# A change to a kernel

A Trainium2 kernel in raw Bass. Each change is traced through the code before it is run; then its result is given, and at the end why.

## The inputs

From the reference program:

~~~python
D_MODEL = 1024
BATCH = 1
SEQ = 512
DEPTH = 2
CHUNK = 64
D_MIX = D_MODEL
HEAD_DIM = 64
N_Q_HEADS = 8
N_KV_HEADS = 2
GQA_GROUP = N_Q_HEADS // N_KV_HEADS
D_ATTN = N_Q_HEADS * HEAD_DIM
D_KV = N_KV_HEADS * HEAD_DIM
WINDOW = 128
WINDOW_CHUNKS = WINDOW // CHUNK
ROPE_THETA = 10000.0
D_LRU = D_MIX - D_ATTN
LRU_BLOCKS = 8
LRU_BLOCK_DIM = D_LRU // LRU_BLOCKS
LRU_CONV_WIDTH = 4
LRU_C = 8.0
D_IN_PROJ = D_ATTN + 2 * D_KV + 2 * D_LRU
D_FF = 3 * D_MODEL
FFN_CONV_WIDTH = 3
N_MOD = 6
NORM_EPS = 1e-6
MASK_VALUE = -1e30
kernel_name = "hybrid_swa_sink_rglru_convffn_sandwich_adaln"
~~~

The reference program's inputs, by name, type and shape:

~~~text
x: float32 [1, 512, 1024]
c: float32 [1, 1024]
positions: int32 [1, 512]
ada_w: float32 [2, 1024, 6144]
ada_b: float32 [2, 6144]
mix_pre_g: float32 [2, 1024]
mix_post_g: float32 [2, 1024]
w_in: float32 [2, 1024, 1792]
attn_sinks: float32 [2, 8]
lru_conv_w: float32 [2, 4, 512]
lru_conv_b: float32 [2, 512]
lru_w_a: float32 [2, 8, 64, 64]
lru_b_a: float32 [2, 512]
lru_w_x: float32 [2, 8, 64, 64]
lru_b_x: float32 [2, 512]
lru_lambda: float32 [2, 512]
grp_g_attn: float32 [2, 512]
grp_g_lru: float32 [2, 512]
w_out: float32 [2, 1024, 1024]
ffn_pre_g: float32 [2, 1024]
ffn_post_g: float32 [2, 1024]
ffn_w_up: float32 [2, 1024, 6144]
ffn_conv_w: float32 [2, 3, 6144]
ffn_conv_b: float32 [2, 6144]
ffn_w_down: float32 [2, 3072, 1024]
~~~

## The kernel

This version passes the check below. Parts that the changes do not touch are left out, as marked.

~~~python
import numpy as np
import concourse.bass as bass
from concourse import mybir
from contextlib import ExitStack
P = 128
DEPTH, SEQ, D = 2, 512, 1024
CHUNK, HD, NQ, NKV = 64, 64, 8, 2
D_ATTN, D_LRU = 512, 512
DFF = 3072
EPS = 1e-6
MASK = -1e30
THETA = 10000.0
KT = D // P
AT, LT = D_ATTN // P, D_LRU // P
QT = SEQ // P
PAIRS = DFF // P
GROUPS = PAIRS // KT
PROJ = ["k"] + ["q"] * AT + ["v"] + ["x"] * LT + ["g"] * LT
NPROJ = len(PROJ)
NOUT = KT
GSTEP = 3 * KT
NCH = NPROJ + NOUT + GROUPS * GSTEP
# ... lines 23 to 57 left out
GRP = 6
SLOTS_W = 6
PE_SHIFT = (0, 2, 4, 6)
SLAB = GRP * P
HALF = SEQ // 2
BACK = 2
def build(nc, A):
# ... lines 65 to 67 left out
    with ctx:
# ... lines 69 to 81 left out
        mH = sb("mH", [P, KT, SEQ], fp32r)
        mL = sb("mL", [P, KT, SEQ], fp32r)
# ... lines 84 to 90 left out
        hH = sb("hH", [P, KT, SEQ], fp32r)
        hL = sb("hL", [P, KT, SEQ], fp32r)
# ... lines 93 to 102 left out
        ones = sb("ones", [P, P])
# ... lines 104 to 122 left out
        def bank(b, n=1):
            return ps[:, b * SEQ:(b + n) * SEQ]
# ... lines 125 to 139 left out
        xsq = [Rf[:, 0:4 * HALF], Rf[:, 4 * HALF:8 * HALF]]
# ... lines 141 to 146 left out
        RING = [n for n in range(DEPTH * NCH) if n not in SIDE]
        def ring_next(n, ahead):
            at_ = RING.index(n) + ahead
            return RING[at_] if at_ < len(RING) else None
# ... lines 151 to 170 left out
        def block_pair(n, kt):
            if n < GRP:
                at_ = slice(kt * SLAB + n * P, kt * SLAB + (n + 1) * P)
# ... lines 174 to 199 left out
        w_in = [sem(f"w_in{i}") for i in range(SLOTS_W)]
# ... lines 201 to 222 left out
        x_half, xsq_ready, x_summed = sem("x_half"), sem("xsq_ready"), sem("x_summed")
        x_cols, x_sd, x_rs, x_rb = sem("x_cols"), sem("x_sd"), sem("x_rs"), sem("x_rb")
# ... lines 225 to 249 left out
        def pair_done(l, stage, h, i):
            if h == 0:
                return half_done, halves_before(l, stage) + i + 1
            first = [0, NPROJ, FFN0, NCH - GRP][stage]
# ... lines 254 to 258 left out
        STAT_BANK = [0, 4]
        POST_BANK = [1, 7]
        X_BANK = [6, 7]
        def norm_half(l, k, h):
            return 2 * (2 * l + k) + h + 1
# ... lines 264 to 282 left out
        FIRST_X = PROJ.index("x")
        FIRST_G = NPROJ - LT
# ... lines 285 to 294 left out
        for _g in range(GROUPS):
            for _p in range(GRP // 2 if _g == 0 else 0, KT):
                _n = 2 if _g == 0 and _p < GRP else 1
# ... lines 298 to 302 left out
        assert _u == DEPTH * NMOD * KT, _u
        UNIT0 = 2 * KT - len(PE_SHIFT)
        IN_UNITS = range(2 * KT, 3 * KT)
        LATE_UNITS = range(3 * KT, DEPTH * NMOD * KT)
        def unit_slot(u):
            return u % 2 if u in IN_UNITS else 2 + u % 3
# ... lines 309 to 313 left out
        def _(sp):
# ... lines 315 to 329 left out
            def refill(n):
                if n is None:
                    return
                if n < 2 * GRP:
                    sp.wait_ge(*[(group_kt, 2), (group_kt, 3), (group_kt, 4), (group_kt, 6),
                                 (chunk_done, GRP), (chunk_done, GRP)][slot(n)])
                else:
                    sp.wait_ge(chunk_done, ring_next(n, -SLOTS_W) + 1)
# ... lines 338 to 344 left out
            for n in range(GRP, GRP + 4):
                refill(n)
            sp.wait_ge(ada_used, 9)
            ada_fill(IN_UNITS[0])
            ada_fill(IN_UNITS[1])
            for n in range(GRP + 4, 2 * GRP):
                refill(n)
            for l in range(DEPTH):
                for i in range(NCH):
                    if l == 0 and i < GRP:
                        continue
                    if l * NCH + i not in SIDE:
                        refill(ring_next(l * NCH + i, SLOTS_W))
                    if i in (NPROJ - 1, NCH - KT - 1):
                        first = l * NCH + (NPROJ + NOUT if i == NPROJ - 1 else NCH) - 2
                        sp.wait_ge(chunk_done, l * NCH + i + 1)
                        load(first)
                        load(first + 1)
# ... lines 363 to 372 stand in the diff
                            unit_refill(u, u - 2)
                        sp.wait_ge(o_mm, QT)
                        for u in LATE_UNITS[:3]:
                            ada_fill(u)
# ... lines 377 to 382 left out
            for h in range(2):
                for q in range(2):
                    sp.wait_ge(x_half, 2 * (norm_half(DEPTH - 1, 1, h) - 1) + q + 1)
# ... lines 386 to 389 left out
        def _(pool):
# ... lines 391 to 397 left out
            const(ones[:, :], 1.0)
# ... lines 399 to 406 left out
            def link(ins):
                W.mark(ins)
                pool.wait_ge(pool_self, W.n)
            pool.wait_ge(sin_ready, 2)
            link(GTS(sinT[:, :], sinT[:, :], sign, 0.0, ALU.mult, ALU.add))
            link(GTT(cosT[:, :], cosT[:, :], cosT[:, :], ALU.mult))
# ... lines 413 to 416 left out
            link(GTT(s2, s2, s1, ALU.mult))
            link(GTT(s1, s2, s2, ALU.mult))
            link(GTS(s3, s1, 1.0 / 17, 1.0 / 15, ALU.mult, ALU.add))
            for k in range(13, 0, -2):
                link(GTT(s3, s3, s1, ALU.mult))
                link(GTS(s3, s3, 1.0 / k, 1.0, ALU.add, ALU.mult))
            link(GTT(s3, s3, s2, ALU.mult))
            link(GTS(s1, lam, -0.5, 0.0, ALU.mult, ALU.max))
            link(GTT(s3, s3, s1, ALU.add))
            link(GTS(spl[:, :, :], s3, 8.0, 0.0, ALU.mult, ALU.add))
# ... lines 427 to 429 left out
        def _(act):
# ... lines 431 to 433 left out
            def split_step(n):
                if n is None or n >= DEPTH * NCH:
                    return
                act.wait_ge(*landed(n))
                nc.scalar.activation(high_of(n), raw_of(n), ACT.Copy).then_inc(w_hi, 1)
# ... lines 439 to 448 left out
            def post_root(l, k, h):
                at_ = slice(2 * h, 2 * h + 2)
                if k == 0:
                    act.wait_ge(var_ready, 2 * l + h + 1)
                    nc.scalar.activation(sdp[:, at_], var4[:, at_], ACT.Sqrt).then_inc(post_sd, 1)
                else:
                    act.wait_ge(post_cols, norm_half(l, k, h))
                    nc.scalar.activation(sdp[:, at_], bank(STAT_BANK[h])[:, 0:2], ACT.Sqrt, bias=eps,
                                         scale=1.0 / D).then_inc(post_sd, 1)
            def x_squares(l, k, h, q):
                act.wait_ge(x_half, 2 * (norm_half(l, k, h) - 1) + q + 1)
                nc.scalar.activation(xsq[q].rearrange("p (j t) -> p j t", j=4), x4[:, 4 * q:4 * q + 4, part_of(h)],
                                     ACT.Square).then_inc(xsq_ready, 1)
            def x_root(l, k, h):
                act.wait_ge(x_cols, norm_half(l, k, h))
# ... lines 464 to 473 left out
            nc.scalar.activation(nil[:, :], ones[:, :], ACT.Copy, scale=0.0).then_inc(nil_ready, 1)
# ... lines 475 to 502 left out
            def in_swaps(l, h, i):
# ... lines 504 to 510 left out
                if i == 2:
                    if h == 0:
                        act.wait_ge(v_pad, l + 1)
                    nc.scalar.activation(vT[:, CHUNK + h * HALF:CHUNK + (h + 1) * HALF],
                                         pair_bank(h, i)[:, HALF:2 * HALF], ACT.Copy).then_inc(v_copied, 1)
# ... lines 516 to 520 left out
            for l in range(DEPTH):
                B = l * NCH
                par_l = par[:, l, :]
                def x_bias(j):
                    act.wait_ge(chunk_done, B + FIRST_X + j + 1)
                    nc.scalar.activation(xc[:, j, :], bank(in_bank(FIRST_X + j)), ACT.Identity, bias=pcol(l, "lcb", j),
                                         scale=pcol(l, "lcw", (CONVW - 1) * LT + j)).then_inc(x_base, 1)
                def gate_out(j):
                    act.wait_ge(chunk_done, B + FIRST_G + j + 1)
                    act.wait_ge(gated_ready, l * LT + j + 1)
                    if j < LT - 1:
                        nc.scalar.activation(xc[:, j, :], bank(in_bank(FIRST_G + j)), ACT.Copy).then_inc(g_copied, 1)
# ... lines 533 to 582 left out
                def lru_high(j):
                    act.wait_ge(lru_tmp, lru_no(l, j))
                    nc.scalar.activation(mH[:, AT + j, :], yt(AT + j), ACT.Copy).then_inc(lru_hi, 1)
# ... lines 586 to 733 left out
                U0 = B + FFN0
# ... lines 735 to 740 left out
                split_step(U0)
                x_squares(l, 0, 0, 1)
                split_step(U0 + 1)
                out_evict(1, 2)
                split_step(U0 + 2)
                split_step(U0 + 3)
# ... lines 747 to 755 left out
                split_step(U0 + 4)
                hi_half(l, 0, 0, 6)
                hi_half(l, 0, 0, 7)
                split_step(U0 + 5)
# ... lines 760 to 779 left out
                if l + 1 < DEPTH:
                    act.dma_start(gw[:, :, :], A["gw"][l + 1]).then_inc(gw_in, 16)
                for p in range(3):
                    pair_base(1, p)
                    for c in range(2 * p, 2 * p + 2):
                        if c:
                            split_step(ring_next(U0 + c, SLOTS_W - 1))
                    pair_gelu(1, p)
                    pair_high(1, p)
                for g in range(GROUPS):
                    for c in range(GRP if g == 0 else 0, 2 * KT):
# ... lines 791 to 797 left out
                                                 ACT.Gelu_apprx_tanh).then_inc(f_gelu, 1)
                        act.wait_ge(chunk_done, n + 1)
                        col = g * KT + p + (c % 2) * PAIRS
                        nc.scalar.activation(
# ... lines 802 to 811 stand in the diff
                        split_step(ring_next(B + down_no(g, j), SLOTS_W - 1))
                fetch_sqrt()
                D0 = B + down_no(GROUPS - 1, 0)
                N0 = B + NCH
                act.wait_ge(dn_read, dn_no(l, GROUPS - 1, 0))
                nc.scalar.activation(sum_full, yt(0), ACT.Square)
                split_step(D0 + 5)
                act.wait_ge(dn_read, dn_no(l, GROUPS - 1, 1))
                square(l, 1, 0, yt(1))
                split_step(D0 + 6)
                split_step(D0 + 7)
# ... lines 823 to 832 left out
                split_step(N0)
                down_squares(0, 0)
                split_step(N0 + 1)
# ... lines 836 to 838 left out
                if l == DEPTH - 1:
# ... lines 840 to 844 left out
                split_step(N0 + 2)
                x_squares(l, 1, 0, 0)
                split_step(N0 + 3)
# ... lines 848 to 858 left out
                split_step(N0 + 4)
                hi_half(l, 1, 0, 6)
                hi_half(l, 1, 0, 7)
                split_step(N0 + 5)
# ... lines 863 to 876 left out
                split_step(N0 + 6)
                split_step(N0 + 7)
                in_swaps(l + 1, 1, 2)
        @block.vector
        def _(dve):
            V = Tally(dve_self)
            TT, TS, STT = nc.vector.tensor_tensor, nc.vector.tensor_scalar, nc.vector.scalar_tensor_tensor
            def self_wait():
                dve.wait_ge(dve_self, V.n)
            def link(ins):
                V.mark(ins)
                self_wait()
            def lo_chunk(n):
                if n is None or n >= DEPTH * NCH:
                    return
                dve.wait_ge(w_hi, w_no(n))
                TT(low_of(n), raw_of(n), high_of(n).bitcast(fp32), ALU.subtract).then_inc(w_lo, 1)
# ... lines 894 to 903 left out
            def mod_unit(u):
                seg, kt = divmod(u, KT)
                dve.wait_ge(ada_in[unit_slot(u)], unit_fill(u) * 16)
                dot_unit(ada_slots[unit_slot(u)], seg, kt)
                if kt == KT - 1:
                    dve.wait_ge(ada_used, used)
                    link(TT(mod[:, seg, :], mod[:, seg, :], bias_col(seg), ALU.add))
            def factors(l, which):
# ... lines 912 to 914 left out
                if which % 2 == 0:
                    link(STT(out=fac[:, l, which, :], in0=m, scalar=1.0, in1=g, op0=ALU.add, op1=ALU.mult))
                else:
                    link(TT(fac[:, l, which, :], m, g, ALU.mult))
            def add_square(l, k, s, h):
                dve.wait_ge(sq_ready, add_no(l, k, s))
                TT(sum_of[h], sum_of[h], sqb[add_no(l, k, s) % 2], ALU.add).then_inc(sq_used, 1)
                dve.wait_ge(sq_used, add_no(l, k, s))
            def post_variance(l, h):
                dve.wait_ge(post_cols, norm_half(l, 0, h))
                at_ = slice(2 * h, 2 * h + 2)
                STT(out=var4[:, at_], in0=bank(STAT_BANK[h])[:, 0:2], scalar=1.0 / D, in1=eps_a[:, at_],
                    op0=ALU.mult, op1=ALU.add).then_inc(var_ready, 1)
            def post_recip(l, k, h):
                dve.wait_ge(post_sd, norm_half(l, k, h))
                at_ = slice(2 * h, 2 * h + 2)
                nc.vector.reciprocal(rsp[:, at_], sdp[:, at_]).then_inc(post_rs, 1)
            def x_update(l, k, h, q):
                dve.wait_ge(post_rb, norm_half(l, k, h))
                if k == 0:
                    dve.wait_ge(out_copied, l * KT + 4 * h + 4)
                for j in range(4 * q, 4 * q + 4):
                    V.mark(STT(out=yt(j)[:, part_of(h)], in0=yt(j)[:, part_of(h)], scalar=fac[:, l, 2 * k + 1, j:j + 1],
                               in1=bank(POST_BANK[h])[:, 0:HALF], op0=ALU.mult, op1=ALU.mult))
# ... lines 939 to 948 stand in the diff
                nc.vector.reciprocal(rsx[:, at_], sdx[:, at_]).then_inc(x_rs, 1)
            def tmp_half(l, k, h, j):
                gains = fac[:, l, 2, :] if k == 0 else fac[:, l + 1, 0, :]
                dve.wait_ge(x_rb, norm_half(l, k, h))
                dve.wait_ge(x_half, 2 * (norm_half(l, k, h) - 1) + j // 4 + 1)
                STT(out=yt(j)[:, part_of(h)], in0=xt(j)[:, part_of(h)], scalar=gains[:, j:j + 1],
                    in1=bank(X_BANK[h])[:, 0:HALF], op0=ALU.mult, op1=ALU.mult).then_inc(tmp_ready, 1)
            def lo_half(l, k, h, j):
                bias = mod[:, l * NMOD + 3, :] if k == 0 else mod[:, (l + 1) * NMOD, :]
                dve.wait_ge(hi_ready, h_ready(l, k, h, j))
                STT(out=hL[:, j, part_of(h)], in0=yt(j)[:, part_of(h)], scalar=bias[:, j:j + 1],
                    in1=hi_of(hL)[:, j, part_of(h)], op0=ALU.add, op1=ALU.subtract).then_inc(lo_ready, 1)
            def hi_of(dst):
                return (hH if dst is hL else mH)[:, :, :].bitcast(fp32)
            dve.wait_ge(early_in, 48)
            dve.wait_ge(c_exp, 1)
            link(TS(ctmp, ctmp, 1.0, None, ALU.add))
            link(nc.vector.reciprocal(ctmp, ctmp))
            TT(csil, craw, ctmp, ALU.mult).then_inc(csil_ready, 1)
            ang, turns = R[:, 0, :], R[:, 1, :]
            link(nc.vector.tensor_copy(R[:, 2, :], sq[:, :].bitcast(i32)))
            link(TS(ang, R[:, 2, :], freq, None, ALU.mult))
            for unit in (COARSE, 1.0):
                link(TS(turns, ang, 1.0 / (TWO_PI * unit), ROUND_MAGIC, ALU.mult, ALU.add))
                link(TS(turns, turns, ROUND_MAGIC, None, ALU.subtract))
                for piece in PI_PARTS:
                    link(STT(out=ang, in0=turns, scalar=-piece * unit, in1=ang, op0=ALU.mult, op1=ALU.add))
            PI = 3.1415925
            TS(ang, ang, PI, -PI, ALU.min, ALU.max).then_inc(ang_ready, 1)
            for h in range(1, 4):
                dve.wait_ge(presq_ready, h + 1)
                TT(scr[:, :], scr[:, :], presq[h], ALU.add).then_inc(presq_used, 1)
                dve.wait_ge(presq_used, h)
            TT(ssq, scr[:, 0:SEQ], scr[:, SEQ:2 * SEQ], ALU.add).then_inc(ssq_ready, 1)
            dve.wait_ge(params_in, 16)
            gain_pre = par[:, 0, COLS["mix_pre"]:COLS["mix_pre"] + KT]
            link(STT(out=gain1, in0=bias_col(1), scalar=1.0, in1=gain_pre, op0=ALU.add, op1=ALU.mult))
# ... lines 986 to 988 left out
            for kt in range(KT):
# ... lines 990 to 1002 left out
                TT(mod[:, 0, kt:kt + 1], sums, bias_col(0, kt, 1), ALU.add).then_inc(shift_ready, 1)
# ... lines 1004 to 1009 left out
                TT(slab_of(wL, kt), slab_of(raw, kt), slab_of(wH, kt).bitcast(fp32), ALU.subtract).then_inc(slab_lo, 1)
                dve.wait_ge(shift_ready, kt + 1)
                dve.wait_ge(hi_ready, kt + 1)
                STT(out=hL[:, kt, :], in0=rt(kt), scalar=mod[:, 0, kt:kt + 1], in1=hi_of(hL)[:, kt, :],
# ... lines 1014 to 1018 left out
            def rope(l, h, i):
# ... lines 1020 to 1029 left out
                if i == 0:
                    TT(kd[:, CHUNK + h * HALF:CHUNK + (h + 1) * HALF], t1[:, 0:HALF], t2[:, 0:HALF], ALU.add)
                    TT(yt(0)[:, part_of(h)], t1[:, HALF:], t2[:, HALF:], ALU.add).then_inc(rope_done, 1)
                else:
                    first = 2 * i - 1
                    TT(y4[:, first:first + wide, part_of(h)], both(t1), both(t2), ALU.add).then_inc(rope_done, 1)
            for l in range(DEPTH):
                B = l * NCH
# ... lines 1038 to 1062 left out
                def normalise(t):
# ... lines 1064 to 1070 left out
                    TT(sc, sc, bc(d8), ALU.mult).then_inc(p_ready, 1)
# ... lines 1072 to 1076 left out
                def taps(j):
                    acc = bank(in_bank(FIRST_X + j))
                    dve.wait_ge(x_base, l * LT + j + 1)
                    for k in range(CONVW - 2, -1, -1):
# ... lines 1081 to 1084 left out
                        if k:
                            link(ins)
                    ins.then_inc(taps_done, 1)
                def drives(j):
                    dve.wait_ge(aT_ready, l * LT + j + 1)
                    link(STT(out=R[:, j, :], in0=Adec[:, j, :], scalar=1.0, in1=R[:, j, :],
                             op0=ALU.add, op1=ALU.mult))
                    link(TS(Adec[:, j, :], R[:, j, :], -1.0, 1.0, ALU.mult, ALU.add))
                    STT(out=R[:, j, :], in0=Adec[:, j, :], scalar=1.0, in1=R[:, j, :],
                        op0=ALU.add, op1=ALU.mult).then_inc(b2_ready, 1)
                def gated(j):
                    dve.wait_ge(sig_done, l * LT + j + 1)
                    TT(I[:, j, :], I[:, j, :], xc[:, j, :], ALU.mult).then_inc(gated_ready, 1)
                def drive(j):
                    dve.wait_ge(root_ready, l + 1)
                    dve.wait_ge(gated_ready, l * LT + j + 1)
                    TT(I[:, j, :], I[:, j, :], R[:, j, :], ALU.mult).then_inc(drive_ready, 1)
# ... lines 1102 to 1105 left out
                def product(j):
# ... lines 1107 to 1111 left out
                    TT(yt(AT + j), yt(AT + j), xc[:, j, :], ALU.mult).then_inc(l_ready, 1)
                def lru_sum(j):
                    dve.wait_ge(lsq_ready, l * LT + j + 1)
                    link(TT(I[:, 0, :], I[:, 0, :], I[:, j, :], ALU.add))
                def attn_low(t):
                    dve.wait_ge(attn_hi, l * QT + t + 1)
                    at_ = slice(t * P, (t + 1) * P)
                    for j in range(AT):
                        last = STT(out=mL[:, j, at_], in0=bank(O_BANK)[:, j * P:(j + 1) * P], scalar=pcol(l, "g_attn", j),
                                   in1=mH[:, j, at_].bitcast(fp32), op0=ALU.mult, op1=ALU.subtract)
                    last.then_inc(attn_lo, 1)
                O0 = B + NPROJ
                if l == 0:
                    dve.wait_ge(rope_ready, 1)
                    nc.vector.memset(vT[:, 0:CHUNK], 0.0).then_inc(v_pad, 1)
                    mod_unit(IN_UNITS[0])
# ... lines 1128 to 1133 left out
                    rope(0, 1, 0)
                    softmax(0)
                    taps(0)
                    lo_chunk(B + 10)
                    rope(0, 1, 1)
# ... lines 1139 to 1144 stand in the diff
                    gated(0)
                    taps(2)
                    lo_chunk(B + 13)
                    taps(3)
                    lo_chunk(O0)
                    drives(0)
                    normalise(1)
                    softmax(2)
                    lo_chunk(O0 + 1)
                    attn_low(0)
                    out_squares(0)
# ... lines 1156 to 1162 stand in the diff
                    attn_low(1)
                    drives(1)
                    gated(3)
                    drives(2)
                    mod_unit(IN_UNITS[3])
# ... lines 1168 to 1173 left out
                    mod_unit(IN_UNITS[4])
                    lo_chunk(O0 + 4)
                    drive(0)
                    mod_unit(IN_UNITS[5])
                    drive(1)
                    lo_chunk(O0 + 5)
                    mod_unit(IN_UNITS[6])
                    drive(2)
                    mod_unit(IN_UNITS[7])
# ... lines 1183 to 1258 left out
                TT(ratio, sd8[:, 0:QT], rs8[:, QT:2 * QT], ALU.mult).then_inc(rs_ready, 1)
# ... lines 1260 to 1265 left out
                def lru_low(j):
                    dve.wait_ge(lru_hi, lru_no(l, j))
                    TT(mL[:, AT + j, :], yt(AT + j), mH[:, AT + j, :].bitcast(fp32), ALU.subtract).then_inc(lru_lo, 1)
# ... lines 1269 to 1279 left out
                def pair_taps(h, p):
                    dve.wait_ge(p_base, l * 6 + 3 * h + p + 1)
                    at_ = h * HALF
                    for back in (1, BACK):
                        for c in (2 * p, 2 * p + 1):
                            col = p + (c % 2) * PAIRS
                            w = pcol(l, "fcw", (2 - back) * 2 * PAIRS + col)
                            buf, acc = R[:, c % 4, :], pair_bank(h, p)[:, (c % 2) * HALF:(c % 2 + 1) * HALF]
                            if h:
                                V.mark(STT(out=buf[:, at_:at_ + back], in0=edge[:, c, BACK - back:BACK], scalar=w,
                                           in1=buf[:, at_:at_ + back], op0=ALU.mult, op1=ALU.add))
                            ins = STT(out=buf[:, at_ + back:at_ + HALF], in0=acc[:, 0:HALF - back], scalar=w,
                                      in1=buf[:, at_ + back:at_ + HALF], op0=ALU.mult, op1=ALU.add)
                            if back == 1:
                                V.mark(ins)
                        if back == 1:
                            if h == 0:
                                accs = pair_bank(h, p).rearrange("p (c t) -> p c t", c=2)
                                nc.vector.tensor_copy(edge[:, 2 * p:2 * p + 2, :], accs[:, :, HALF - BACK:HALF])
                            self_wait()
                    ins.then_inc(p_taps, 1)
                def pair_product(h, p):
                    dve.wait_ge(p_gelu, l * 6 + 3 * h + p + 1)
                    dve.wait_ge(p_taps, l * 6 + 3 * h + p + 1)
                    TT(I[:, 2 + p % 2, part_of(h)], I[:, p % 2, part_of(h)], R[:, (2 * p + 1) % 4, part_of(h)],
                       ALU.mult).then_inc(p_mul, 1)
                def pair_low(h, p):
# ... lines 1307 to 1310 left out
                    ins = TT(mL[:, p, part_of(h)], I[:, 2 + p % 2, part_of(h)], mH[:, p, part_of(h)].bitcast(fp32),
# ... lines 1312 to 1314 left out
                U0 = B + FFN0
                factors(l, 1)
                late(6, 3)
                add_square(l, 0, 0, 0)
                late(9, 3)
                add_square(l, 0, 1, 0)
                late(12, 1)
                add_square(l, 0, 2, 0)
                dve.sem_inc(post_summed, 1)
                late(13, 1)
                post_variance(l, 0)
# ... lines 1326 to 1339 stand in the diff
                add_square(l, 0, 4, 1)
                lo_half(l, 0, 0, 0)
                tmp_half(l, 0, 0, 2)
                tmp_half(l, 0, 0, 3)
                lo_half(l, 0, 0, 1)
                add_square(l, 0, 5, 1)
# ... lines 1346 to 1352 left out
                post_recip(l, 0, 1)
                tmp_half(l, 0, 0, 6)
                tmp_half(l, 0, 0, 7)
                lo_half(l, 0, 0, 5)
# ... lines 1357 to 1366 stand in the diff
                lo_half(l, 0, 1, 0)
                tmp_half(l, 0, 1, 2)
                lo_half(l, 0, 1, 1)
                tmp_half(l, 0, 1, 3)
# ... lines 1371 to 1389 left out
                for p in range(3):
                    pair_taps(1, p)
                    for c in range(2 * p, 2 * p + 2):
                        if c:
                            lo_chunk(ring_next(U0 + c, SLOTS_W - 1))
                    pair_product(1, p)
                    pair_low(1, p)
                for g in range(GROUPS):
                    for c in range(GRP if g == 0 else 0, 2 * KT):
# ... lines 1399 to 1404 left out
                        link(STT(out=buf[:, 1:], in0=acc[:, 0:SEQ - 1],
                                 scalar=pcol(l, "fcw", 2 * PAIRS + col),
                                 in1=buf[:, 1:], op0=ALU.mult, op1=ALU.add))
                        STT(out=buf[:, 2:], in0=acc[:, 0:SEQ - 2],
                            scalar=pcol(l, "fcw", col),
                            in1=buf[:, 2:], op0=ALU.mult, op1=ALU.add).then_inc(f_taps, 1)
                        if c % 2:
# ... lines 1412 to 1422 stand in the diff
                    for j in range(KT):
                        n = B + down_no(g, j)
                        dve.wait_ge(chunk_done, n + 1)
                        acc = bank(4 + j % 2)
                        if g == 0:
                            nc.vector.tensor_copy(yt(j), acc).then_inc(dn_read, 1)
                        else:
                            TT(yt(j), acc, yt(j), ALU.add).then_inc(dn_read, 1)
                        lo_chunk(ring_next(n, SLOTS_W - 1))
                        units(down_no(g, j))
                D0 = B + down_no(GROUPS - 1, 0)
                N0 = B + NCH
                last_l = l == DEPTH - 1
                def down_full(j):
                    dve.wait_ge(chunk_done, D0 + j + 1)
                    TT(yt(j), bank(4 + j % 2), yt(j), ALU.add).then_inc(dn_read, 1)
                def down_half(h, i):
                    dve.wait_ge(*pair_done(l, DOWN_, h, i))
                    ys = y4[:, 2 + 2 * i:4 + 2 * i, part_of(h)]
                    TT(ys, pair_bank(h, i).rearrange("p (j t) -> p j t", j=2), ys, ALU.add).then_inc(dn_half, 1)
                def fold_full(h):
                    link(TT(sum_of[h][:, 0:HALF], sum_of[h][:, 0:HALF], sum_full[:, part_of(h)], ALU.add))
                    dve.sem_inc(post_summed, 1)
                down_full(0)
                lo_chunk(D0 + 5)
                down_full(1)
                lo_chunk(D0 + 6)
                lo_chunk(D0 + 7)
                factors(l, 3)
                dve.wait_ge(sq_ready, add_no(l, 1, 0))
                TT(sum_full, sum_full, sqb[add_no(l, 1, 0) % 2], ALU.add).then_inc(sq_used, 1)
                dve.wait_ge(sq_used, add_no(l, 1, 0))
                lo_chunk(N0)
                down_half(0, 0)
                lo_chunk(N0 + 1)
                down_half(0, 1)
                add_square(l, 1, 1, 0)
                down_half(0, 2)
                add_square(l, 1, 2, 0)
                fold_full(0)
                if last_l:
                    post_recip(l, 1, 0)
                    down_half(1, 0)
                    x_update(l, 1, 0, 0)
                    down_half(1, 1)
                    x_update(l, 1, 0, 1)
                    add_square(l, 1, 3, 1)
                    down_half(1, 2)
                    add_square(l, 1, 4, 1)
                    fold_full(1)
                    post_recip(l, 1, 1)
                    x_update(l, 1, 1, 0)
# ... lines 1475 to 1490 stand in the diff
                down_half(1, 2)
                tmp_half(l, 1, 0, 2)
                tmp_half(l, 1, 0, 3)
                lo_half(l, 1, 0, 1)
                add_square(l, 1, 4, 1)
# ... lines 1496 to 1501 left out
                post_recip(l, 1, 1)
                tmp_half(l, 1, 0, 6)
                tmp_half(l, 1, 0, 7)
                lo_half(l, 1, 0, 5)
# ... lines 1506 to 1515 stand in the diff
                tmp_half(l, 1, 1, 1)
                lo_half(l, 1, 1, 0)
                tmp_half(l, 1, 1, 2)
                lo_half(l, 1, 1, 1)
# ... lines 1520 to 1535 left out
                lo_chunk(N0 + 6)
                lo_chunk(N0 + 7)
                rope(l + 1, 1, 2)
        @block.tensor
        def _(pe):
            def mm(out, a, b, start, stop, **kw):
                return nc.tensor.matmul(out, a, b, start=start, stop=stop, **kw)
            def tile_products(acc, n, hi_, lo_, ready=None, midway=None):
                pe.wait_ge(w_lo, w_no(n))
                for kt in range(KT):
# ... lines 1546 to 1548 left out
                    if ready:
                        hi_sem, hi_value, lo_sem, lo_value = ready(kt)
                        pe.wait_ge(hi_sem, hi_value)
                        mm(acc, a, hi_[:, kt, :], kt == 0, False)
                        mm(acc, al, hi_[:, kt, :], False, False)
                        pe.wait_ge(lo_sem, lo_value)
                        last = mm(acc, a, lo_[:, kt, :], False, kt == KT - 1)
                        continue
                    mm(acc, a, hi_[:, kt, :], kt == 0, False)
                    mm(acc, a, lo_[:, kt, :], False, False)
                    last = mm(acc, al, hi_[:, kt, :], False, kt == KT - 1)
                last.then_inc(chunk_done, 1)
            def open_bank(h, i):
                mm(pair_bank(h, i), nil[:, :], nil[:, 0:1].broadcast_to([P, SEQ]), True, False)
            def half_products(acc, n, h, hi_, lo_, kts, opens, closes, ready=None):
                for kt in kts:
                    a, al = block_pair(n, kt)
                    first = opens and kt == kts[0]
                    final = closes and kt == KT - 1
                    if ready:
                        hi_sem, hi_value, lo_sem, lo_value = ready(kt)
                        pe.wait_ge(hi_sem, hi_value)
                        mm(acc, a, hi_[:, kt, part_of(h)], first, False)
                        mm(acc, al, hi_[:, kt, part_of(h)], False, False)
                        pe.wait_ge(lo_sem, lo_value)
                        last = mm(acc, a, lo_[:, kt, part_of(h)], False, final)
                        continue
                    mm(acc, a, hi_[:, kt, part_of(h)], first, False)
                    mm(acc, a, lo_[:, kt, part_of(h)], False, False)
                    last = mm(acc, al, hi_[:, kt, part_of(h)], False, final)
                return last
            def pair_acc(h, i, c):
                return pair_bank(h, i)[:, (c % 2) * HALF:(c % 2 + 1) * HALF]
# ... lines 1582 to 1586 left out
            def first_group():
                for h in range(2):
                    for i in range(GRP // 2):
                        open_bank(h, i)
                for kt in range(KT - 2):
                    pe.wait_ge(slab_lo, kt + 1)
                    pe.wait_ge(hi_ready, kt + 1)
                    for c in range(GRP):
                        a, al = block_pair(c, kt)
                        for h in range(2):
                            mm(pair_acc(h, c // 2, c), a, hH[:, kt, part_of(h)], False, False)
                            mm(pair_acc(h, c // 2, c), al, hH[:, kt, part_of(h)], False, False)
# ... lines 1599 to 1601 left out
                    for c in range(GRP):
                        a, al = block_pair(c, kt)
                        for h in range(2):
                            last = mm(pair_acc(h, c // 2, c), a, hL[:, kt, part_of(h)], False, False)
                    last.then_inc(group_kt, 1)
                for h in range(2):
                    for c in range(GRP):
                        for kt in range(KT - 2, KT):
# ... lines 1610 to 1613 left out
                            last = half_products(pair_acc(h, c // 2, c), c, h, hH, hL, [kt], False, c % 2 == 1)
                        finish(last, h, c)
            def next_group(n0, l, k, between):
                ready = lambda h: lambda kt: (hi_ready, h_ready(l, k, h, kt), lo_ready, h_ready(l, k, h, kt))
                for h in range(2):
                    open_bank(h, 0)
                    open_bank(h, 1)
                    for kt in range(KT - 2):
                        pe.wait_ge(hi_ready, h_ready(l, k, h, kt))
                        for c in range(4):
                            if h == 0 and kt == 0:
                                pe.wait_ge(w_lo, w_no(n0 + c))
                            a, al = block_pair(n0 + c, kt)
                            mm(pair_acc(h, c // 2, c), a, hH[:, kt, part_of(h)], False, False)
                            mm(pair_acc(h, c // 2, c), al, hH[:, kt, part_of(h)], False, False)
                        pe.wait_ge(lo_ready, h_ready(l, k, h, kt))
                        for c in range(4):
                            a, al = block_pair(n0 + c, kt)
                            mm(pair_acc(h, c // 2, c), a, hL[:, kt, part_of(h)], False, False)
                        between(h, kt)
                    for c in range(4):
                        last = half_products(pair_acc(h, c // 2, c), n0 + c, h, hH, hL, [KT - 2, KT - 1], False,
                                             c % 2 == 1, ready(h) if c == 0 else None)
                        finish(last, h, c)
# ... lines 1638 to 1644 stand in the diff
                out = bank(6) if lru is not None else bank(7)
                def cols(g, src):
                    for t in range(QT):
                        last = mm(out[:, g * QT + t:g * QT + t + 1], src[:, t * P:(t + 1) * P], ones[:, 0:1], True, True)
                    return last
# ... lines 1650 to 1654 left out
            def half_sums(h, at_, src):
                for t in range(2):
                    for g in range(2):
                        first = g * HALF + t * P
                        last = mm(bank(STAT_BANK[h])[:, at_ + t:at_ + t + 1], src[:, first:first + P], ones[:, 0:1],
                                  g == 0, g == 1)
                return last
            def half_spread(b, h, rs):
                for t in range(2):
                    last = mm(bank(b)[:, t * P:(t + 1) * P], rs[:, 2 * h + t:2 * h + t + 1].broadcast_to([P, P]),
                              ident[:, :], True, True)
                return last
            def post_sums_mm(l, k, h):
                pe.wait_ge(post_summed, norm_half(l, k, h))
                half_sums(h, 0, sum_of[h]).then_inc(post_cols, 1)
            def post_spread(l, k, h):
# ... lines 1671 to 1678 stand in the diff
            def norm_spread(m, b, rs=rs8):
                pe.wait_ge(rs_ready, m + 1)
                for t in range(QT):
                    last = mm(bank(b)[:, t * P:(t + 1) * P], rs[:, t:t + 1].broadcast_to([P, P]), ident[:, :], True, True)
                last.then_inc(rb_ready, 1)
            def shift_sums(kt):
                pe.wait_ge(stage_in[2 * kt + 1], 16)
                for k in range(KT):
                    last = mm(bank(7)[:, 8 + kt:9 + kt], stage[:, 2 * kt + 1, k * P:(k + 1) * P], csil[:, k:k + 1],
# ... lines 1688 to 1692 left out
            for kt in range(KT):
                last = mm(bank(4, 2)[:, kt * P:(kt + 1) * P], csil[:, kt:kt + 1].broadcast_to([P, P]), ident[:, :],
# ... lines 1695 to 1700 left out
            for l in range(DEPTH):
                B = l * NCH
                def gates(j):
# ... lines 1704 to 1710 left out
                    mm(bank(ba), gw[:, j, :], xc[:, j, :], True, True)
                    mm(bank(bx), gw[:, LT + j, :], xc[:, j, :], True, True).then_inc(gate_mm, 1)
                def values(h):
                    pe.wait_ge(v_copied, 2 * l + h + 1)
                    pe.wait_ge(rope_done, rope_no(l, h, 2) if h == 0 else rope_no(l, h, 0))
                    for w in range(4):
                        first = (4 * h + w) * CHUNK
                        last = nc.tensor.transpose(bank(VALUE_BANK[h])[:, w * P:(w + 1) * P],
                                                   vT[:, first:first + P], ident[:, :])
                    last.then_inc(vw_mm, 1)
                def scores_mm(t):
# ... lines 1722 to 1724 left out
                    for s in range(NQ):
                        at_ = HD * (s // AT)
                        for half in range(2):
                            w = (2 * t + half) * CHUNK
                            last = mm(bank(0, 2)[half * CHUNK:(half + 1) * CHUNK, s * P:(s + 1) * P],
                                      yt(s % AT)[at_:at_ + HD, w:w + CHUNK],
                                      kd[at_:at_ + HD, w:w + P], True, True)
                    last.then_inc(s_mm, 1)
                def probs_transposed(t):
                    pe.wait_ge(p_ready, l * QT + t + 1)
                    if t == 0:
                        pe.wait_ge(rope_done, (l + 1) * GRP)
# ... lines 1737 to 1782 left out
                def behind(i):
# ... lines 1784 to 1787 left out
                    if i == FIRST_X + 1 and l == 0:
                        scores_mm(1)
                    if i == FIRST_X + 1 and l == 1:
                        gates(0)
                    if i == FIRST_X + 2 and l == 0:
                        gates(0)
                    if i == FIRST_X + 2 and l == 1:
                        probs_transposed(0)
                    if i == FIRST_X + 3 and l == 0:
                        gates(1)
                    if i == FIRST_X + 3 and l == 1:
# ... lines 1799 to 1801 left out
                    if i == FIRST_G and l == 0:
                        scores_mm(2)
                    if i == FIRST_G and l == 1:
                        probs_transposed(1)
                    if i == FIRST_G + 1 and l == 0:
                        outputs_mm(1)
                        gates(3)
                    if i == FIRST_G + 2 and l == 0:
                        outputs_mm(2)
                    if i == FIRST_G + 3 and l == 1:
# ... lines 1812 to 1816 left out
                for i in range(GRP, NPROJ):
                    if i >= GRP + 2:
                        if i - 2 < FIRST_G:
                            pe.wait_ge(taps_done, l * LT + i - 2 - FIRST_X + 1)
                        else:
                            pe.wait_ge(g_copied, l * LT + i - 2 - FIRST_G + 1)
                    tile_products(bank(in_bank(i)), B + i, hH, hL, midway=lambda: midway(i))
                    behind(i)
                O0, U0 = B + NPROJ, B + FFN0
# ... lines 1826 to 1828 left out
                for h in range(2):
                    pe.wait_ge(attn_hi, l * QT + 2 * h + 2)
                    pe.wait_ge(attn_lo, l * QT + 2 * h + 2)
                    for c in range(GRP):
# ... lines 1833 to 1836 left out
                        half_products(pair_acc(h, c // 2, c), O0 + c, h, mH, mL, range(AT), False, False)
# ... lines 1838 to 1847 left out
                for h in range(2):
                    for c in range(GRP):
                        last = half_products(pair_acc(h, c // 2, c), O0 + c, h, mH, mL, range(AT, KT), False,
                                             c % 2 == 1, lru_ready if h == 0 and c == 0 else None)
# ... lines 1852 to 1858 stand in the diff
                            pe.wait_ge(w_lo, w_no(O0 + c))
                        last = half_products(pair_acc(h, c // 2, c), O0 + c, h, mH, mL, range(KT), True, True)
                        finish(last, h, c)
                x_sums_mm(l, 0, 0)
                x_spread(l, 0, 0)
                def statistics(k):
                    def between(h, at_):
                        if h:
                            return
                        if at_ == 1:
                            post_sums_mm(l, k, 1)
                        if at_ == 3:
# ... lines 1871 to 1877 stand in the diff
                for g in range(GROUPS):
                    for c in range(GRP if g == 0 else 0, 2 * KT):
                        u = g * 2 * KT + c
                        if u in (8, 9, 10, 11):
# ... lines 1882 to 1884 left out
                        tile_products(bank(up_bank(u)), B + up_no(g, c), hH, hL)
                    for j in range(KT if g < GROUPS - 1 else 2):
# ... lines 1887 to 1892 left out
                        tile_products(bank(4 + j % 2), B + down_no(g, j), mH, mL, ready)
                D0 = B + down_no(GROUPS - 1, 0)
                for h in range(2):
                    for c in range(2, KT):
                        i = c // 2 - 1
                        if h == 0:
                            pe.wait_ge(w_lo, w_no(D0 + c))
                            if c == 2:
# ... lines 1901 to 1916 stand in the diff
                    post_sums_mm(l, 1, 1)
                    post_spread(l, 1, 1)
def columns(a):
    a = np.asarray(a)
    return np.swapaxes(a.reshape(*a.shape[:-1], a.shape[-1] // P, P), -1, -2)
def kernel(**inputs):
# ... lines 1923 to 1925 left out
    L = DEPTH
# ... lines 1927 to 1953 left out
    slabs = np.ascontiguousarray(stream[:GRP].reshape(GRP, P, KT, P).transpose(2, 1, 0, 3)).reshape(KT, P, SLAB)
# ... lines 1955 to 1996 left out
~~~

## The check

Each version is built for the chip and then run in the instruction-level simulator with its race detector on. The run must end, and the outputs must be finite and agree with the reference within bounds. A version can fail by a data race, a semaphore race, a deadlock, NaN or inf, wrong values, a read of memory that it has not written, or a refusal by the build. The simulator fills memory that was never written with NaN and refuses most reads of bytes that still belong to an earlier tile.

## Change 1, to the kernel above

~~~diff
--- before.py
+++ after.py
@@ -363,10 +363,11 @@
                     if l == 0 and i in UNITS and not NPROJ <= i < FFN0:
                         for u in UNITS[i]:
                             unit_refill(unit_after(u), u)
-                    if l == 0 and i == FIRST_G:
+                    if l == 0 and i == FIRST_X:
                         unit_refill(IN_UNITS[2], IN_UNITS[0])
-                    if l == 0 and i == FIRST_G + 2:
+                    if l == 0 and i == FIRST_X + 3:
                         unit_refill(IN_UNITS[3], IN_UNITS[1])
+                    if l == 0 and i == FIRST_G + 1:
                         unit_refill(IN_UNITS[4], IN_UNITS[2])
                     if l == 0 and i == NPROJ - 1:
                         for u in IN_UNITS[5:]:
@@ -802,10 +803,10 @@
                             R[:, c % 4, :], bank(up_bank(u)), ACT.Identity,
                             bias=par_l[:, COLS["fcb"] + col:COLS["fcb"] + col + 1],
                             scale=pcol(l, "fcw", 2 * 2 * PAIRS + col)).then_inc(f_base, 1)
-                        split_step(ring_next(n, SLOTS_W - 1))
                         if c % 2:
                             act.wait_ge(f_mul, f_no(l, u) // 2)
                             nc.scalar.activation(mH[:, p, :], I[:, 2 + p % 2, :], ACT.Copy).then_inc(act_hi, 1)
+                        split_step(ring_next(n, SLOTS_W - 1))
                     if g == GROUPS - 1:
                         break
                     for j in range(KT):
@@ -939,10 +940,9 @@
                 self_wait()
                 xs, ys = x4[:, 4 * q:4 * q + 4, part_of(h)], y4[:, 4 * q:4 * q + 4, part_of(h)]
                 TT(xs, xs, ys, ALU.add).then_inc(x_half, 1)
-            def x_sums(l, k, h):
-                dve.wait_ge(xsq_ready, 2 * norm_half(l, k, h))
-                link(TT(xsq[0], xsq[0], xsq[1], ALU.add))
-                TT(xsq[0][:, 0:2 * HALF], xsq[0][:, 0:2 * HALF], xsq[0][:, 2 * HALF:], ALU.add).then_inc(x_summed, 1)
+            def x_fold(l, k, h, q):
+                dve.wait_ge(xsq_ready, 2 * (norm_half(l, k, h) - 1) + q + 1)
+                TT(xsq[q][:, 0:2 * HALF], xsq[q][:, 0:2 * HALF], xsq[q][:, 2 * HALF:], ALU.add).then_inc(x_summed, 1)
             def x_recip(l, k, h):
                 dve.wait_ge(x_sd, norm_half(l, k, h))
                 at_ = slice(2 * h, 2 * h + 2)
@@ -1139,6 +1139,7 @@
                     lo_chunk(B + 11)
                     rope(0, 1, 2)
                     lo_chunk(B + 12)
+                    mod_unit(IN_UNITS[1])
                     taps(1)
                     normalise(0)
                     softmax(1)
@@ -1156,7 +1157,6 @@
                     gated(1)
                     normalise(2)
                     softmax(3)
-                    mod_unit(IN_UNITS[1])
                     gated(2)
                     out_squares(1)
                     mod_unit(IN_UNITS[2])
@@ -1326,14 +1326,18 @@
                 post_recip(l, 0, 0)
                 x_update(l, 0, 0, 0)
                 x_update(l, 0, 0, 1)
-                add_square(l, 0, 3, 1)
+                x_fold(l, 0, 0, 0)
                 lo_chunk(U0)
-                x_sums(l, 0, 0)
+                x_fold(l, 0, 0, 1)
                 late(14, 2)
                 factors(l, 2)
-                lo_chunk(U0 + 1)
+                add_square(l, 0, 3, 1)
+                if l:
+                    lo_chunk(U0 + 1)
+                x_recip(l, 0, 0)
+                if l == 0:
+                    lo_chunk(U0 + 1)
                 lo_chunk(U0 + 2)
-                x_recip(l, 0, 0)
                 lo_chunk(U0 + 3)
                 tmp_half(l, 0, 0, 0)
                 tmp_half(l, 0, 0, 1)
@@ -1357,10 +1361,11 @@
                 lo_half(l, 0, 0, 6)
                 x_update(l, 0, 1, 0)
                 lo_half(l, 0, 0, 7)
+                lo_chunk(U0 + 4)
                 x_update(l, 0, 1, 1)
-                lo_chunk(U0 + 4)
+                x_fold(l, 0, 1, 0)
+                x_fold(l, 0, 1, 1)
                 lo_chunk(U0 + 5)
-                x_sums(l, 0, 1)
                 x_recip(l, 0, 1)
                 tmp_half(l, 0, 1, 0)
                 tmp_half(l, 0, 1, 1)
@@ -1412,11 +1417,10 @@
                             dve.wait_ge(f_gelu, f_no(l, u) // 2)
                             dve.wait_ge(f_taps, f_no(l, u))
                             TT(I[:, 2 + p % 2, :], I[:, p % 2, :], buf, ALU.mult).then_inc(f_mul, 1)
-                        lo_chunk(ring_next(n, SLOTS_W - 1))
-                        if c % 2:
                             dve.wait_ge(act_hi, pr + 1)
                             TT(mL[:, p, :], I[:, 2 + p % 2, :], mH[:, p, :].bitcast(fp32),
                                ALU.subtract).then_inc(act_lo, 1)
+                        lo_chunk(ring_next(n, SLOTS_W - 1))
                         units(up_no(g, c))
                     if g == GROUPS - 1:
                         break
@@ -1475,16 +1479,17 @@
                     x_update(l, 1, 1, 1)
                     continue
                 factors(l + 1, 0)
+                post_recip(l, 1, 0)
                 down_half(1, 0)
-                post_recip(l, 1, 0)
                 x_update(l, 1, 0, 0)
                 x_update(l, 1, 0, 1)
+                x_fold(l, 1, 0, 0)
+                down_half(1, 1)
+                x_fold(l, 1, 0, 1)
                 lo_chunk(N0 + 2)
-                down_half(1, 1)
-                x_sums(l, 1, 0)
-                lo_chunk(N0 + 3)
                 add_square(l, 1, 3, 1)
                 x_recip(l, 1, 0)
+                lo_chunk(N0 + 3)
                 tmp_half(l, 1, 0, 0)
                 tmp_half(l, 1, 0, 1)
                 lo_half(l, 1, 0, 0)
@@ -1506,10 +1511,11 @@
                 lo_half(l, 1, 0, 6)
                 x_update(l, 1, 1, 0)
                 lo_half(l, 1, 0, 7)
+                lo_chunk(N0 + 4)
                 x_update(l, 1, 1, 1)
-                lo_chunk(N0 + 4)
+                x_fold(l, 1, 1, 0)
+                x_fold(l, 1, 1, 1)
                 lo_chunk(N0 + 5)
-                x_sums(l, 1, 1)
                 x_recip(l, 1, 1)
                 nc.vector.memset(vT[:, 0:CHUNK], 0.0).then_inc(v_pad, 1)
                 tmp_half(l, 1, 1, 0)
@@ -1638,7 +1644,9 @@
                     for c in range(4, GRP):
                         if h == 0:
                             pe.wait_ge(w_lo, w_no(n0 + c))
-                        last = half_products(pair_acc(h, c // 2, c), n0 + c, h, hH, hL, range(KT), True, True)
+                        half_products(pair_acc(h, c // 2, c), n0 + c, h, hH, hL, range(KT // 2), True, False)
+                        between(h, KT + GRP + c)
+                        last = half_products(pair_acc(h, c // 2, c), n0 + c, h, hH, hL, range(KT // 2, KT), False, True)
                         finish(last, h, c)
                         between(h, KT + c)
             def norm_cols(m, lru=None):
@@ -1671,8 +1679,13 @@
                 pe.wait_ge(post_rs, norm_half(l, k, h))
                 half_spread(POST_BANK[h], h, rsp).then_inc(post_rb, 1)
             def x_sums_mm(l, k, h):
-                pe.wait_ge(x_summed, norm_half(l, k, h))
-                half_sums(h, 2, xsq[0]).then_inc(x_cols, 1)
+                pe.wait_ge(x_summed, 2 * norm_half(l, k, h))
+                for t in range(2):
+                    for g in range(4):
+                        first = g % 2 * HALF + t * P
+                        last = mm(bank(STAT_BANK[h])[:, 2 + t:3 + t], xsq[g // 2][:, first:first + P], ones[:, 0:1],
+                                  g == 0, g == 3)
+                last.then_inc(x_cols, 1)
             def x_spread(l, k, h):
                 pe.wait_ge(x_rs, norm_half(l, k, h))
                 half_spread(X_BANK[h], h, rsx).then_inc(x_rb, 1)
@@ -1852,7 +1865,7 @@
                         finish(last, h, c)
                         if h == 1 and c == 1:
                             post_sums_mm(l, 0, 0)
-                        if h == 1 and c == 3:
+                        if h == 1 and c == 2:
                             post_spread(l, 0, 0)
                     for c in range(GRP, NOUT):
                         if h == 0:
@@ -1871,7 +1884,7 @@
                             post_spread(l, k, 1)
                         if at_ == KT + 4:
                             x_sums_mm(l, k, 1)
-                        if at_ == KT + 5:
+                        if at_ == KT + GRP + 5:
                             x_spread(l, k, 1)
                     return between
                 next_group(U0, l, 0, statistics(0))
@@ -1901,16 +1914,17 @@
                                 pe.wait_ge(f_taps, f_no(l, 2 * PAIRS - 1))
                         elif c == 4:
                             pe.wait_ge(dn_read, dn_no(l, GROUPS - 1, 1))
-                        last = half_products(pair_acc(h, i, c), D0 + c, h, mH, mL, range(KT), True, True)
+                        half_products(pair_acc(h, i, c), D0 + c, h, mH, mL, range(KT // 2), True, False)
+                        if h == 1 and c == 3:
+                            post_spread(l, 1, 0)
+                        if h == 1 and c == 7 and l + 1 < DEPTH:
+                            x_spread(l, 1, 0)
+                        last = half_products(pair_acc(h, i, c), D0 + c, h, mH, mL, range(KT // 2, KT), False, True)
                         finish(last, h, c)
                         if h == 1 and c == 2:
                             post_sums_mm(l, 1, 0)
-                        if h == 1 and c == 3:
-                            post_spread(l, 1, 0)
                         if h == 1 and c == 6 and l + 1 < DEPTH:
                             x_sums_mm(l, 1, 0)
-                        if h == 1 and c == 7 and l + 1 < DEPTH:
-                            x_spread(l, 1, 0)
                 if l + 1 < DEPTH:
                     next_group(B + NCH, l, 1, statistics(1))
                 else:
~~~

### Trace

1. Hunks in order.
 - SP: the refills of IN_UNITS[2..4] move to i = FIRST_X, FIRST_X+3, FIRST_G+1 (`ada_used`, slots 0/1).
 - ACT, wide FFN loop: `split_step` moves behind `act_hi`.
 - DVE: `x_sums` becomes `x_fold` per q; `x_summed` now rises twice per half (`xsq`, inside `R`).
 - DVE: `mod_unit(IN_UNITS[1])` moves ahead of `taps(1)`.
 - DVE, k=0 half 0: folds, `add_square(3)`, `x_recip`, `lo_chunk(U0+1)` are reordered. Half 1: `lo_chunk(U0+4)` is earlier and the folds precede `lo_chunk(U0+5)`.
 - DVE, wide loop: `lo_chunk` goes after `act_lo`.
 - DVE, k=1: `post_recip` goes before `down_half(1,0)`; folds split around `down_half(1,1)`.
 - PE: `next_group` c=4,5 are cut into two kt ranges with a new `between(h, KT+GRP+c)`; `x_sums_mm` takes four terms; `post_spread(l,0,0)` moves to c==2; `x_spread(l,k,1)` goes mid c=5; in the down loop `post_spread` goes mid c=3 and `x_spread` mid c=7.

2. SP refills. PROJ gives FIRST_X=6, FIRST_G=10, NPROJ=14. At i=6 chunk 12 is refilled, then the wait is for IN_UNITS[0], which DVE uses at the head of its l=0 stretch. At i=9 chunk 15 is refilled, then the wait is for IN_UNITS[1], used right after `lo_chunk(B+12)`; chunk 12 is already issued. At i=11 chunk 17 is refilled, then the wait is for IN_UNITS[2]. Could DVE need chunk 18 before that unit? `lo_chunk(O0+4)` is chunk 18 and stands after `mod_unit(IN_UNITS[4])`; IN_UNITS[4] is now issued at i=11, ahead of chunk 18. No printed DVE cycle appears. The position of ACT's `split_step(18)` is left out.

3. Slots and counts. `unit_slot` gives u%2: 16,18,20 use slot 0 and 17,19 slot 1. The unit order is unchanged, so per-slot fills and `ada_used` totals keep their order. IN_UNITS[1] was loaded by `ada_fill(IN_UNITS[1])` before the loop, so the earlier read has its data. The scratch of `dot_unit` is left out.

4. Wide loop. At odd c, ACT does gelu, base, `wait_ge(f_mul, ...)`, `act_hi`, then `split_step` of the ring chunk five ahead. DVE does taps, `f_mul`, waits `act_hi`, `act_lo`, then `lo_chunk`. `f_mul` needs `f_gelu` and `f_taps`, both preceding on ACT and DVE. `act_hi` needs only `f_mul`. PE's current chunk had its low part five ring steps before, so PE's current chunk does not wait on the moved split. The order of `w_hi` and `w_lo` increments is the same.

5. Fold arithmetic. HALF=256, and each `xsq[q]` has 1024 columns, four tiles by 256. A fold leaves two 256-column sums in columns 0:512. PE reads g=0..3: q=g//2, first = (g%2)*256 + t*128. For t=1, g=3 that is xsq[1] columns 384:512. All eight tiles enter, start at g==0 and stop at g==3. Norms numbered 1..6 give `x_summed` 2..12, and PE waits for `2 * norm_half`. `xsq_ready` per q is 2*(nh-1)+q+1, matching ACT's q=0 then q=1 order.

6. PE now reads xsq[1] too. Can ACT overwrite it for half 1 early? `x_squares(l,k,1,q)` waits `x_half`, raised by DVE after `x_recip(l,k,0)`, which waits `x_sd`, behind ACT's root and `x_cols`, raised on the last of the eight matmuls. PE matmuls complete in program order per the Trainium skill's TensorE page, so both tiles were read.

7. After half 1, xsq[1] columns 0:512 are R[:,2,:]. Who writes them next? In k=0 the pair stage writes R[:, c%4]; c=0 comes first and hits R[:,0], which PE already read in the old kernel in the same matmul batch. Whatever orders that write after `x_cols` also covers R[:,2], written later by the same stage. For k=1, DVE work follows `x_recip(l,1,1)`; ACT's swap destinations are left out.

8. DVE half 0, k=0. `x_fold(0)` and `x_fold(1)` need x_squares q=0,1. ACT prints `x_squares(l, 0, 0, 1)` before `out_evict(1, 2)`. Delaying `add_square(3)` delays `sq_used` for the square two later, on the same `sqb` slot. That square comes with a later evict, and DVE reaches `add_square(3)` before `x_recip`, so the evict can proceed. At l=0 `lo_chunk(U0+1)` comes after `x_recip`; PE runs `x_sums_mm(l,0,0)` before `next_group(U0,...)`, so it does not need U0+1.

9. PE `post_spread(l,0,0)` at c==2. It waits `post_rs`, from DVE `post_recip`, itself from ACT's root and `post_variance`, with `post_sums_mm` at c==1. On DVE nothing printed between needs c=3. ACT's position of `post_root` against `out_evict(1,1)`, and SP's late loads, are left out. Bank 1 is POST_BANK[0]; were it pair_bank(1,1), the old spread too would overwrite an unread pair.

10. Down loop, l=0. Mid c=3 the PE waits `post_rs`. The old DVE order had `down_half(1,0)`, needing c=3, first, which would close a cycle; the diff puts `post_recip` first. Is bank 1 pair_bank(1,0), now mid-accumulation? In the last layer the old code already ran `post_recip(l,1,0)` before `down_half(1,0)`, so bank 1 could not be that pair. Mid c=7 waits `x_rs`: DVE's path to `x_recip` needs `down_half(1,1)` (c=5), `lo_chunk(N0+2)` and `add_square(3,1)`; `down_half(1,2)` is after it. N0+2 and N0+3 sit six ring places behind D0+2 and D0+3 (D0+6 and D0+7 being side chunks), finished by then. Bank 6 is not pair_bank(1,2), since the old `x_recip` also preceded `down_half(1,2)`.

11. Interleaving x_fold(0) with `down_half(1,1)`: ACT prints `split_step(N0 + 2)`, `x_squares(l, 1, 0, 0)`, `split_step(N0 + 3)` contiguously, so q=0 needs nothing from `down_half(1,1)`. If q=1 waits on squares of that pair, DVE supplies it before `x_fold(1)`.

12. `next_group` splitting: range(4) opens at kt=0 without closing; range(4,8) has opens False and stops at kt=7. `between` receives 18 and 19; KT+GRP+5 = 19 matches once, and the other codes 1, 3 and 12 do not collide. The wait mid c=5 is for `x_rs`, from `x_recip(l,k,1)`, after `x_sums_mm` at 12. DVE needs only `lo_chunk(U0+5)` or (N0+5) before it. In k=0 ACT's root must precede its pair writes into R, so no wait on c=5 stands ahead of it. Bank 7 is read by `x_update` for half 1 during this group, so it is likely not pair_bank(0,2), which opens at c=4.

13. Weighing. No printed line closes a cycle or leaves a read unordered. The riskiest new access is PE's read of xsq[1], closed by `x_cols`, `x_sd` and `x_recip` before the next `x_half`. The residual risk is a deadlock through ACT or SP order in the omitted lines, chiefly at the c==2 spread. The forecast is a pass.

Verdict before the run: it passes the check (chance of passing: 81 in 100).

### Result

The version passed the check.

## Why change 1 passed

A near version deadlocked:

~~~text
DeadlockException: Deadlock detected!
simulate(): machine quiescent with 57 timeline(s) still parked — deadlock:
  core 0 I-11605: parked on SemWait { wait: SyncWait { sync_type: semaphore, id: 96, ant_name: Some("barrier_Pool_Activation_PE_DVE_SP_gather"), wait_mode: sem_ge_imm, wait_value: Some(4), wait_reg: None }, receive_overhead_ns: 8 }
  core 0 I-1441: parked on SemWait { wait: SyncWait { sync_type: semaphore, id: 235, ant_name: Some("dn_half"), wait_mode: sem_ge_imm, wait_value: Some(4), wait_reg: None }, receive_overhead_ns: 8 }
[cut]
~~~

From that version to this one:

~~~diff
--- before.py
+++ after.py
@@ -1480,6 +1480,6 @@
                     continue
                 factors(l + 1, 0)
+                post_recip(l, 1, 0)
                 down_half(1, 0)
-                post_recip(l, 1, 0)
                 x_update(l, 1, 0, 0)
                 x_update(l, 1, 0, 1)
~~~

The tensor queue in the down loop now runs `post_spread(l, 1, 0)` between the two kt ranges of c=3 at h=1. It waits on `post_rs`, which only `post_recip` raises. For h=1 the first pair is c=2,3, so `down_half(1, 0)` waits for c=3, whose second half and `finish` stand behind that spread in program order. If DVE ran `down_half(1, 0)` first, the two engines would wait on each other. The line that keeps it right is `post_recip(l, 1, 0)` placed directly after `factors(l + 1, 0)`, ahead of `down_half(1, 0)`. The `last_l` branch already had that order.

The near version differs only in that order, and it hung. Its message shows a wait for `dn_half` to reach 4. In layer 0 `down_half(0, 0)`, `down_half(0, 1)` and `down_half(0, 2)` give 3, so the fourth increment is the missing `down_half(1, 0)`. The parked reader is likely ACT's squares of that pair. The entries for DVE and the tensor engine are cut, so the `post_rs` side is read from the code. The rule, that in-order queues with a crossed pair of waits cannot advance, comes from the code and agrees with the message.

On a chip. No chip run of this version is shown, and a pass in the simulator leaves that open.

The trace in hindsight. The forecast was right. Step 10 decided it: it names the old DVE order as one that "would close a cycle" and the moved `post_recip` as what prevents it, which the near version's run confirms. Steps 2, 8, 9 and 11 rest partly on left-out SP or ACT lines; in step 11, "q=0 needs nothing from" the later pair depends on unprinted ACT lines before `split_step(N0 + 2)`. Steps 9, 10 and 12 infer bank identity from the passing kernel, because `pair_bank` is not printed. The pass settles, for the simulator, the doubt about the c==2 spread and the bank doubts.

To carry over. When a semaphore wait is moved into the middle of an accumulation on the tensor queue, check that the engine raising that semaphore does not first wait for that accumulation to finish, in every layer branch.
